# A change to a kernel

A Trainium2 kernel in Tile for eight cores. Each change is traced through the code before it is run; then its result is given, and at the end why.

## The inputs

From the reference program:

~~~python
D_MODEL = 1024
BATCH = 1
SEQ = 256
DEPTH = 2
GRID_W = 64
CTX_LEN = 256
RET_HEADS = 4
RET_DK = 128
RET_DV = 256
RET_CHUNK = 128
RET_GAMMA_EXP0 = 5
NA_HEADS = 8
NA_DH = 64
NA_KH_MAX = 8
NA_KW = 16
FOU_GROUPS = 4
FOU_DG = 128
N_BRANCH = 3
D_FF = 2816
ROPE_BASE = 10000.0
LN_EPS = 1e-6
RET_QK_W = RET_HEADS * RET_DK
RET_V_W = RET_HEADS * RET_DV
NA_W = NA_HEADS * NA_DH
FOU_W = FOU_GROUPS * FOU_DG
SPLIT_SIZES = (RET_QK_W, RET_QK_W, RET_V_W, RET_V_W, NA_W, NA_W, NA_W, FOU_W, N_BRANCH * D_MODEL)
SPLIT_POINTS = tuple(sum(SPLIT_SIZES[:i + 1]) for i in range(len(SPLIT_SIZES) - 1))
D_IN = sum(SPLIT_SIZES)
DEEPNORM_ALPHA = (2 * DEPTH) ** 0.25
DEEPNORM_BETA = (8 * DEPTH) ** -0.25
kernel_name = 'hybrid_retention_natten_fnet_prefix_trunk'
~~~

The reference program's inputs, by name, type and shape, before any split over the cores:

~~~text
x: bfloat16 [1, 256, 1024]
c: bfloat16 [1, 1024]
ctx: bfloat16 [1, 256, 1024]
c_ctx: bfloat16 [1024]
ada_w: bfloat16 [2, 1024, 9216]
ada_b: bfloat16 [2, 9216]
ln_w: bfloat16 [2, 3, 1024]
ln_b: bfloat16 [2, 3, 1024]
ffa_w1: bfloat16 [2, 1024, 2816]
ffa_w3: bfloat16 [2, 1024, 2816]
ffa_w2: bfloat16 [2, 2816, 1024]
mix_w_in: bfloat16 [2, 1024, 8192]
ret_decay_logit: bfloat16 [2, 2, 4]
ret_gn_w: bfloat16 [2, 1024]
ret_gn_b: bfloat16 [2, 1024]
ret_w_out: bfloat16 [2, 1024, 1024]
na_rpb: bfloat16 [2, 8, 15, 31]
na_w_out: bfloat16 [2, 512, 1024]
fou_w_out: bfloat16 [2, 512, 1024]
mix_w_o: bfloat16 [2, 1024, 1024]
ffb_w1: bfloat16 [2, 1024, 2816]
ffb_w3: bfloat16 [2, 1024, 2816]
ffb_w2: bfloat16 [2, 2816, 1024]
~~~

## The kernel

This version passes the check below. Parts that the changes do not touch are left out, as marked.

~~~python
import numpy as np
import ml_dtypes
from concourse import mybir
import concourse.bass as bass
bf = mybir.dt.bfloat16
f32 = mybir.dt.float32
i32 = mybir.dt.int32
ALU = mybir.AluOpType
ACTF = mybir.ActivationFunctionType
G = [list(range(8))]
C8 = ("core_a", "core_b", "hbm")
ALPHA = float(4 ** 0.25)
EPS = 1e-6
NBF = ml_dtypes.bfloat16
def input_shard_spec():
    return {
        "c": (None, C8),
        "c_ctx": (C8,),
        "ada_w": (None, C8, None),
        "ffa_w1": (None, None, C8),
        "ffa_w3": (None, None, C8),
        "ffa_w2": (None, C8, None),
# ... lines 23 to 34 left out
def _tables():
    p = np.arange(128)
    T = {}
# ... lines 38 to 53 left out
    ang = 2 * np.pi * np.outer(p, p) / 128.0
    sc = 1.0 / np.sqrt(256.0 * 128.0)
    cd = np.stack([np.cos(ang) * sc, -np.sin(ang) * sc], 1)
    T["dftd"] = cd.reshape(128, 2, 2, 64).transpose(0, 2, 1, 3).reshape(128, 2, 128)
    msk = np.full((128, 2, 256), -1e30)
    for qt in range(2):
        for pp in range(128):
            c = pp % 64
            st = min(max(c - 8, 0), 48)
            for i in range(4):
                msk[pp, qt, i * 64 + st : i * 64 + st + 16] = 0.0
    T["msk"] = msk
    m = (np.arange(2)[None, :] * 128 + p[:, None])[:, :, None]
    T["expo"] = n[None, None, :] - m
    order = ["ident", "rot", "cs", "dftn", "msk", "expo"]
    A = {"all": np.concatenate([T[k].reshape(128, -1) for k in order], 1), "dftd": T["dftd"]}
    return {k: np.ascontiguousarray(v.astype(NBF)) for k, v in A.items()}
NTB = 2816
def kernel(tc, ins, outs):
    nc = tc.nc
    V, S, PE, GP, SY = nc.vector, nc.scalar, nc.tensor, nc.gpsimd, nc.sync
    T = {k: nc.inline_tensor(v, name="tb_" + k) for k, v in _tables().items()}
    pid = SY.partition_id()
    from contextlib import ExitStack
    es = ExitStack()
    with es:
        cst = es.enter_context(tc.sbuf_pool(name="cst", bufs=1))
        wp = es.enter_context(tc.sbuf_pool(name="wp", bufs=2))
        ap = es.enter_context(tc.sbuf_pool(name="ap", bufs=2))
        sp = es.enter_context(tc.sbuf_pool(name="sp", bufs=2))
        pm = es.enter_context(tc.psum_pool(name="pm", bufs=4))
        py = es.enter_context(tc.psum_pool(name="py", bufs=2))
        pz = es.enter_context(tc.psum_pool(name="pz", bufs=1))
        class Driver:
            def __init__(self):
                self.gens, self.now, self.done = [], 0, set()
            def add(self, prio, gen):
                self.gens.append([prio, 0 if not self.gens else self.now, None, gen])
                self.gens.sort(key=lambda g: g[0])
            def run(self):
                while self.gens:
                    for g in self.gens:
                        if g[2] is not None and g[2] in self.done:
                            g[1], g[2] = max(g[1], self.now), None
                    free = [g for g in self.gens if g[2] is None]
                    ready = [g for g in free if g[1] <= self.now]
                    if not ready:
                        self.now = min(g[1] for g in free)
                        continue
                    g = ready[0]
                    try:
                        r = next(g[3])
                    except StopIteration:
                        self.gens.remove(g)
                        continue
                    if isinstance(r, str):
                        g[2] = r
                    else:
                        self.now += r[0]
                        g[1] = self.now + r[1]
        D = Driver()
        cnt = [0]
        def nm(s):
            cnt[0] += 1
            return f"{s}{cnt[0]}"
        def ptile(shape, dt=f32):
            return pm.tile(shape, dt, tag="mm", name=nm("mm"))
        def stile(shape, dt, tag, bufs=None):
            if bufs:
                return sp.tile(shape, dt, tag=tag, name=nm(tag), bufs=bufs)
            return sp.tile(shape, dt, tag=tag, name=nm(tag))
        cv = cst.tile([128, 2], bf, name="cv")
        S.dma_start(out=cv[:, 0:1], in_=ins["c"].rearrange("a p -> p a"))
        S.dma_start(out=cv[:, 1:2], in_=ins["c_ctx"].rearrange("(p a) -> p a", a=1))
        tb = cst.tile([128, NTB], bf, name="tb")
        ident = tb[:, 0:128]
        S.dma_start(out=ident, in_=T["all"][:, 0:128])
        pkb = cst.tile([72, 2, 128], bf, name="pkb")
        S.dma_start(out=pkb[:], in_=ins["ada_b"].rearrange("l (m p) -> m l p", p=128))
        DEPTH = 3
        chain = []
        def bulk(out, in_):
            i = SY.dma_start(out=out, in_=in_)
            if len(chain) >= DEPTH:
                tc.add_manual_dep(
                    i.ins,
                    chain[-DEPTH].ins.name,
                    mybir.DependencyInfo(mybir.DependencyClass.Sync, mybir.DependencyReason.DATA),
                    reason="bulk loads in turn",
                )
            chain.append(i)
        ada = {}
        def load_ada(l, q):
            t = wp.tile([128, 3072], bf, tag="ada", name=nm("ada"), bufs=2)
            for e in range(2):
                bulk(t[:, e * 1536 : e * 1536 + 1536], ins["ada_w"][l, :, 3072 * q + e * 1536 : 3072 * q + e * 1536 + 1536])
            ada[l, q] = t
        def load_ffn(w1, w3, w2, l):
            a = wp.tile([128, 8, 352], bf, tag="w1", name=nm("w1"), bufs=2)
            for e in range(2):
                bulk(a[:, 4 * e : 4 * e + 4], ins[w1][l, 512 * e : 512 * e + 512].rearrange("(k p) c -> p k c", p=128))
            b = wp.tile([128, 8, 352], bf, tag="w3", name=nm("w3"), bufs=2)
            for e in range(2):
                bulk(b[:, 4 * e : 4 * e + 4], ins[w3][l, 512 * e : 512 * e + 512].rearrange("(k p) c -> p k c", p=128))
            c = wp.tile([128, 3, 1024], bf, tag="w2", name=nm("w2"), bufs=2)
            for e in range(2):
                bulk(c[:, e, :], ins[w2][l, 128 * e : 128 * e + 128])
            bulk(c[0:96, 2, :], ins[w2][l, 256:352])
            return a, b, c
        NW = 1344
        O_RQ, O_RK, O_RG, O_G, O_NQ, O_V = 0, 128, 256, 384, 768, 896
        def load_mix(l):
            t = wp.tile([128, 8, NW], bf, tag="win", name=nm("win"), bufs=1)
            src = ins["mix_w_in"][l]
            hd = pid // 2
            def seg(o, off, w):
                bulk(t[:, :, o : o + w], src[:, bass.ds(off, w)].rearrange("(k p) c -> p k c", p=128))
# ... lines 171 to 181 left out
            wr = wp.tile([128, 8, 128], bf, tag="wr", name=nm("wr"))
            bulk(wr[:], ins["ret_w_out"][l].rearrange("(k p) c -> p k c", p=128))
            wn = wp.tile([128, 8, 128], bf, tag="wn", name=nm("wn"))
            bulk(wn[0:64], ins["na_w_out"][l].rearrange("(k p) c -> p k c", p=64))
            bulk(wn[64:128], ins["fou_w_out"][l].rearrange("(k p) c -> p k c", p=64))
            wo = wp.tile([128, 1024], bf, tag="wo", name=nm("wo"))
# ... lines 188 to 191 left out
        for st, nme in ((0, "x"), (1, "ctx")):
            t = ap.tile([128, 2, 1024], bf, tag=f"rv{st}", name=nm("xrow"), bufs=1)
            xrow.append(t)
        bulk(xrow[0][:], ins["x"][0].rearrange("(a p) d -> p a d", p=128))
        Wa0 = load_ffn("ffa_w1", "ffa_w3", "ffa_w2", 0)
        bulk(xrow[1][:], ins["ctx"][0].rearrange("(a p) d -> p a d", p=128))
        xo = cst.tile([64, 1024], bf, name="xo")
        for st, nme in ((0, "x"), (1, "ctx")):
            SY.dma_start(out=xo[32 * st : 32 * st + 32, :], in_=ins[nme][0, bass.ds(pid * 32, 32), :])
        load_ada(0, 1)
        pk = cst.tile([104, 128], bf, name="pk")
# ... lines 203 to 206 left out
        lg = cst.tile([1, 4], bf, name="lg")
        S.dma_start(out=lg[:], in_=ins["ret_decay_logit"].rearrange("l d h -> h (l d)"))
        bulk(tb[:, 128:NTB], T["all"][:, 128:NTB])
        dftd = cst.tile([128, 128], bf, name="dftd")
# ... lines 211 to 213 left out
        dftn = tb[:, 768:1792].rearrange("p (a b) -> p a b", a=2)
        msk = tb[:, 1792:2304].rearrange("p (a b) -> p a b", a=2)
        expo = tb[:, 2304:2816]
        onesb = cst.tile([128, 32], bf, name="onesb")
        V.memset(onesb[:], 1.0)
        mhalf = cst.tile([128, 2], f32, name="mhalf")
        V.memset(mhalf[:], -0.5)
        idf = cst.tile([128, 128], f32, name="idf")
        V.tensor_copy(idf[:], ident)
        one1 = cst.tile([1, 128], bf, name="one1")
        V.memset(one1[:], 1.0)
        onef = cst.tile([1, 32], f32, name="onef")
        V.memset(onef[:], 1.0)
        epsf = cst.tile([1, 2], f32, name="epsf")
        V.memset(epsf[:, 0:1], EPS)
        V.memset(epsf[:, 1:2], 0.0)
        cf = cst.tile([128, 2], f32, name="cf")
        S.activation(cf[:], cv[:], ACTF.Tanh, scale=0.5)
        cf2 = cst.tile([128, 2], f32, name="cf2")
        V.scalar_tensor_tensor(cf2[:], cf[:], 1.0, cv[:], ALU.add, ALU.mult)
        cb = cst.tile([128, 4], bf, name="cb")
        V.tensor_scalar(cb[:, 0:2], cf2[:], 0.5, None, ALU.mult)
        V.scalar_tensor_tensor(cb[:, 2:4], cf2[:], 0.5, cb[:, 0:2], ALU.mult, ALU.subtract)
        pkT = cst.tile([128, 104], f32, name="pkT")
        abT = cst.tile([128, 2, 72], f32, name="abT")
        def load_ab():
            pt2 = pm.tile([128, 2, 72], bf, tag="mm", name=nm("pl"))
            for l in range(2):
                PE.transpose(pt2[:, l, :], pkb[:, l, :], ident[0:72, 0:72])
            V.tensor_copy(abT[:], pt2[:])
        def load_params():
            pt = pm.tile([128, 104], bf, tag="mm", name=nm("pl"))
            PE.transpose(pt[:, 0:100], pk[0:100, :], ident[0:100, 0:100])
            V.tensor_copy(pkT[:, 0:100], pt[:, 0:100])
        def lnw(l, j):
            return pkT[:, (l * 3 + j) * 8 : (l * 3 + j) * 8 + 8]
        def lnb(l, j):
            return pkT[:, 48 + (l * 3 + j) * 8 : 48 + (l * 3 + j) * 8 + 8]
        mods = [cst.tile([128, 9, 8, 2], f32, name=f"mods{l}") for l in range(2)]
        def ada_part(l, j0, j1, mul=None):
            n = (j1 - j0) * 16
            ps = pm.tile([128, 24, 4], f32, tag="mm", name=nm("pl"))
            for b in range(j0 * 8, j1 * 8):
                PE.matmul(ps[:, b - j0 * 8, :], ada[l, j0 // 3][:, (b - j0 * 8) * 128 : (b - j0 * 8) * 128 + 128], cb[:], start=True, stop=True)
            yield 700, 300
            mp = stile([128, n], f32, "mp", 1)
            pc = stile([128, n // 2, 2], f32, "mc", 1)
            V.tensor_copy(pc[:], ps[:, :, 0:2])
            V.tensor_tensor(mp[:].rearrange("p (b v) -> p b v", v=2), pc[:], ps[:, :, 2:4], ALU.add)
            rc = stile([128, 8, n], f32, "mr", 1)
            with tc.collective(replica_groups=G, shared_outs=[rc[:]], sems=1, stream="m") as cc:
                (r,) = cc.sems
                inc = cc.remote_dma_broadcast_einops(rc[:], mp[:], remote_sem=r, repeat="R p f -> S p R f")
                cc.wait_inc(r, inc, acquire=[rc[:]])
            yield 0, 4000
            mv = mods[l][:, j0:j1].rearrange("p j t v -> p (j t) v")
            mv1 = mods[l][:, j0:j1].rearrange("p j t v -> p (j t v)")
            V.tensor_reduce(mv1, rc[:].rearrange("p r f -> p f r"), mybir.AxisListType.X, ALU.add)
            V.tensor_tensor(mv, mv, abT[:, l, j0 * 8 : j1 * 8].unsqueeze(2).to_broadcast([128, n // 2, 2]), ALU.add)
            for j in range(j0, j1):
                q = mods[l][:, j]
                if j % 3 == 1:
                    V.tensor_scalar(q, q, 1.0, None, ALU.add)
                elif j % 3 == 2:
                    V.tensor_scalar(q, q, 0.5 if j == 5 else 0.25, None, ALU.mult)
            D.done.add(f"mods{l}{j0 // 3}")
        def bc(v, w=32):
            return v.unsqueeze(2).to_broadcast([128, 8, w])
        def bcr(v, w=32):
            return v.unsqueeze(1).to_broadcast([128, 8, w])
        IS_D = 1.0 / 1024.0
        LNC = {}
        def prep_ln():
            w, b = pkT[:, 0:48], pkT[:, 48:96]
            C = cst.tile([128, 48, 8], bf, name="lnc")
            V.memset(C[:, :, 0], -IS_D)
            V.memset(C[:, :, 4], IS_D)
            V.tensor_scalar(C[:, :, 1], w, IS_D, None, ALU.mult)
            V.scalar_tensor_tensor(C[:, :, 2], w, 2 * IS_D, w, ALU.mult, ALU.mult)
            V.scalar_tensor_tensor(C[:, :, 3], w, 2 * IS_D, b, ALU.mult, ALU.mult)
            V.scalar_tensor_tensor(C[:, :, 5], w, IS_D, w, ALU.mult, ALU.mult)
            V.tensor_scalar(C[:, :, 6], b, IS_D, None, ALU.mult)
            V.scalar_tensor_tensor(C[:, :, 7], b, IS_D, b, ALU.mult, ALU.mult)
            ps = pm.tile([128, 384], f32, tag="mm", name=nm("pl"))
            PE.matmul(ps[0:32, :], onesb[:], C[:].rearrange("p a c -> p (a c)"), start=True, stop=True)
            Q = cst.tile([32, 6, 8], f32, name="lnq")
            V.tensor_reduce(Q[:], ps[0:32, :].rearrange("p (a t c) -> p a c t", a=6, t=8), mybir.AxisListType.X, ALU.add)
            K = cst.tile([32, 6, 6], f32, name="lnk")
            V.tensor_copy(K[:, :, 0], Q[:, :, 1])
            V.tensor_copy(K[:, :, 1], Q[:, :, 5])
            V.tensor_copy(K[:, :, 2], Q[:, :, 3])
            V.tensor_copy(K[:, :, 3], Q[:, :, 6])
            V.tensor_scalar(K[:, :, 4], Q[:, :, 6], 2.0, None, ALU.mult)
            sq = stile([32, 6], f32, "lsq", 1)
            V.tensor_tensor(sq[:], Q[:, :, 6], Q[:, :, 6], ALU.mult)
            V.scalar_tensor_tensor(K[:, :, 5], Q[:, :, 7], EPS, sq[:], ALU.add, ALU.subtract)
            for i in range(6):
                LNC[i // 3, i % 3] = (C[:, 8 * i : 8 * i + 8], K[:, i])
        cvT = cst.tile([128, 8, 2, 6], f32, name="cvT")
        cvB = cst.tile([128, 8, 2, 32], bf, name="cvB")
        V.memset(cvB[:], 0.0)
        CVS = {}
        def prep_cv(l, jn, nxt):
            c = cvT[:]
            bw = lnw(l, jn).unsqueeze(2).to_broadcast([128, 8, 2])
            bb = lnb(l, jn).unsqueeze(2).to_broadcast([128, 8, 2])
            if nxt is None:
                GP.memset(c[:, :, :, 0:4], 0.0)
                GP.tensor_copy(c[:, :, :, 4], bw)
                GP.tensor_copy(c[:, :, :, 5], bb)
            else:
                sc, sh = mods[nxt[0]][:, 3 * nxt[1] + 1], mods[nxt[0]][:, 3 * nxt[1]]
                GP.tensor_tensor(c[:, :, :, 0], sc, bw, ALU.mult)
                GP.tensor_tensor(c[:, :, :, 1], sc, bb, ALU.mult)
                GP.tensor_copy(c[:, :, :, 2], sc)
                GP.tensor_copy(c[:, :, :, 3], sh)
                GP.tensor_scalar(c[:, :, :, 4], bw, ALPHA, None, ALU.mult)
                GP.tensor_scalar(c[:, :, :, 5], bb, ALPHA, None, ALU.mult)
            V.tensor_copy(cvB[:, :, :, 0:6], c)
            V.tensor_tensor(cvB[:, :, :, 6:12], c, cvB[:, :, :, 0:6], ALU.subtract)
            V.tensor_copy(cvB[:, :, :, 12:18], cvB[:, :, :, 0:6])
            yield 0, 2000
            CV = wp.tile([64, 1024], bf, tag="cv", name=nm("cv"), bufs=2)
            pt = pm.tile([64, 1024], bf, tag="mm", name=nm("pl"))
            for t in range(8):
                PE.transpose(pt[:, t * 128 : t * 128 + 128], cvB[:, t].rearrange("p a b -> p (a b)"), ident)
            S.activation(CV[:], pt[:], ACTF.Copy)
            CVS[l, jn] = CV
            D.done.add(f"cv{l}{jn}")
            yield 500, 0
        def rowsum(z):
            zz = stile([128, 8, 2, 32], bf, "zz")
            V.tensor_copy(zz[:, :, 0, :], z)
            S.activation(zz[:, :, 1, :], z, ACTF.Square)
            return zz
        CF = []
        for st in range(2):
            t = cst.tile([32, 4, 6], f32, name=f"cf{st}")
            V.memset(t[:], 0.0)
            V.memset(t[:, 1, 3:4], 1.0)
            V.memset(t[:, 3, 5:6], 1.0)
            CF.append(t)
        CB = [cst.tile([32, 4, 18], bf, name=f"cb{st}") for st in range(2)]
        def gather_h(st, mine):
            h = ap.tile([128, 8, 8, 32], bf, tag=f"h{st}", name=nm("h"), bufs=1)
            with tc.collective(replica_groups=G, shared_outs=[h[:]], sems=1, stream=f"h{st}") as cc:
                (r,) = cc.sems
                inc = cc.remote_dma_broadcast_einops(h[:], mine[:], remote_sem=r, repeat="R p k n -> S p k R n")
                cc.wait_inc(r, inc, acquire=[h[:]])
            return h
        def first_norm(st):
            xr = xrow[st]
            bs = stile([128, 2, 2, 6], f32, "fbs", 1)
            mv = stile([128, 2, 2], f32, "fmv", 1)
            for a in range(2):
                for e in range(2):
                    V.bn_stats(bs[:, a, e], xr[:, a, e * 512 : e * 512 + 512])
                V.bn_aggr(mv[:, a], bs[:, a])
            ve = stile([128, 2], f32, "ve")
            V.tensor_scalar(ve[:], mv[:, :, 1], EPS, None, ALU.add)
            rr = stile([128, 2], f32, "gr")
            GP.tensor_tensor(rr[:], ve[:], mhalf[:], ALU.pow)
            nb = stile([128, 1], f32, "fnb")
            V.scalar_tensor_tensor(nb[:], mv[:, 1, 0:1], -1.0, rr[:, 1:2], ALU.mult, ALU.mult)
            xn = ap.tile([128, 2, 1024], bf, tag=f"src{st}", name=nm("xn"), bufs=1)
            S.activation(xn[:, 1], xr[:, 1], ACTF.Identity, scale=rr[:, 1:2], bias=nb[:])
            V.tensor_scalar(xn[:, 0], xr[:, 0], mv[:, 0, 0:1], rr[:, 0:1], ALU.subtract, ALU.mult)
            out = []
            for q in range(2):
                pt = ptile([128, 4, 256], bf)
                for t in range(4):
                    for a in range(2):
                        PE.transpose(pt[:, t, a * 128 : a * 128 + 128], xn[:, a, (4 * q + t) * 128 : (4 * q + t) * 128 + 128], ident)
                out.append(pt)
            return out
        def first_h(st, pts):
            h = ap.tile([128, 8, 8, 32], bf, tag=f"h{st}", name=nm("h"), bufs=1)
            for t in range(8):
                o = h[:, t].rearrange("p r n -> p (r n)")
                i = pts[t // 4][:, t % 4, :]
                a, b = mods[0][:, 1, t, st : st + 1], mods[0][:, 0, t, st : st + 1]
                if t % 2:
                    S.activation(o, i, ACTF.Identity, scale=a, bias=b)
                else:
                    V.tensor_scalar(o, i, a, b, ALU.mult, ALU.add)
            return h
        def resid0(st, s):
            u = stile([128, 256], f32, f"u{st}", 1)
            V.tensor_scalar(u[:].rearrange("p (a b) -> p a b", a=8), s, ALPHA, None, ALU.mult)
            ps = pz.tile([128, 256], f32, tag=f"z{st}", name=nm("pz"))
            PE.matmul(ps[:], idf[:], u[:], start=True, stop=False)
            return ps
        def rows_of(st, g, pt):
            o = 32 * st
            c, b = CF[st][:, g : g + 2], CB[st]
            V.tensor_copy(b[:, g : g + 2, 0:12].rearrange("p g (a c) -> p g a c", a=2), c.unsqueeze(2).to_broadcast([32, 2, 2, 6]))
            V.tensor_tensor(b[:, g : g + 2, 12:18], c, b[:, g : g + 2, 0:6], ALU.subtract)
            for e in range(2):
                PE.matmul(pt[o : o + 18, e * 32 : e * 32 + 32], b[:, g + e, :], ident[0:32, 0:32], start=True, stop=True)
            rc = stile([64, 64], bf, f"rc{st}{g}", 1)
            V.tensor_copy(rc[o : o + 18, :], pt[o : o + 18, 0:64])
            return rc[o : o + 18, :]
        def boundary(st, src, ps, l, jn, nxt):
            rv = ap.tile([128, 8, 8, 32], bf, tag=f"rv{st}", name=nm("rv"), bufs=1)
            with tc.collective(replica_groups=G, shared_outs=[rv[:]], sems=1, stream=f"r{st}") as cc:
                (r,) = cc.sems
                inc = cc.remote_dma_broadcast_einops(rv[:], src[:], remote_sem=r, rearrange="R p S k n -> S p R k n")
# ... lines 421 to 429 left out
            yield 900, 900
            yield f"cv{l}{jn}"
            C, K = LNC[l, jn]
            CV = CVS[l, jn][32 * st : 32 * st + 18]
            cf = CF[st]
            pt = pm.tile([128, 256], f32, tag="mm", name=nm("pl"))
# ... lines 436 to 440 left out
            yield 450, 0
            sm = stile([32, 6], f32, "st")
            V.tensor_copy(sm[:], pt[0:32, 0:6])
            v = stile([32, 1], f32, "vr")
            V.scalar_tensor_tensor(v[:], sm[:, 0:1], sm[:, 0:1], sm[:, 4:5], ALU.mult, ALU.subtract, reverse1=True)
            GP.tensor_tensor(cf[:, 2, 4:5], v[:], mhalf[0:32, 0:1], ALU.pow)
            r0 = cf[:, 2, 4:5]
            if nxt is not None:
                uaq = stile([32, 3], f32, "uaq")
                V.scalar_tensor_tensor(uaq[:], K[:, 0:3], sm[:, 0:1], sm[:, 1:4], ALU.mult, ALU.add)
                pp = stile([32, 4], f32, "ppq")
                V.scalar_tensor_tensor(pp[:, 0:1], uaq[:, 1:2], sm[:, 0:1], sm[:, 5:6], ALU.mult, ALU.add)
                V.scalar_tensor_tensor(pp[:, 2:3], uaq[:, 0:1], K[:, 4:5], uaq[:, 2:3], ALU.mult, ALU.subtract, reverse1=True)
                V.scalar_tensor_tensor(pp[:, 1:2], uaq[:, 0:1], uaq[:, 0:1], pp[:, 0:1], ALU.mult, ALU.subtract, reverse1=True)
                V.tensor_scalar(pp[:, 3:4], pp[:, 1:2], r0, pp[:, 2:3], ALU.mult, ALU.add)
                v2 = stile([32, 2], f32, "v2")
                V.tensor_scalar(v2[:, 0:1], pp[:, 3:4], r0, K[:, 5:6], ALU.mult, ALU.add)
                GP.tensor_tensor(cf[:, 1, 1:2], v2[:, 0:1], mhalf[0:32, 0:1], ALU.pow)
                V.scalar_tensor_tensor(v2[:, 1:2], uaq[:, 0:1], r0, K[:, 3:4], ALU.mult, ALU.add)
            V.tensor_tensor(cf[:, 3, 4:5], r0, sm[:, 0:1], ALU.mult)
            h = None
            if nxt is not None:
                r2 = cf[:, 1, 1:2]
                V.tensor_scalar(cf[:, 0:2, 0], cf[:, 2:4, 4], r2, None, ALU.mult)
                V.tensor_scalar(cf[:, 1, 2:3], v2[:, 1:2], r2, -1.0, ALU.mult, ALU.mult)
                yield 0, 4000
                rc = rows_of(st, 0, pm.tile([128, 64], f32, tag="mm", name=nm("pl")))
                yield 60, 350
                P = ptile([128, 8, 64])
                for t in range(8):
                    PE.matmul(P[:, t, :], CV[:, t * 128 : t * 128 + 128], rc, start=True, stop=True)
                a = stile([128, 8, 32], f32, "ma", 1)
                V.tensor_tensor(a[:], z, P[:, :, 0:32], ALU.mult)
                mine = ap.tile([128, 8, 32], bf, tag=f"mine{st}", name=nm("mine"))
                V.tensor_tensor(mine[:], a[:], P[:, :, 32:64], ALU.add)
                h = gather_h(st, mine)
                t_h = D.now + 4400
            else:
                yield 0, 1000
            rc = rows_of(st, 2, pm.tile([128, 64], f32, tag="mm", name=nm("pl")))
            yield 500, 350
            if nxt is None:
                P = ptile([128, 8, 64])
                for t in range(8):
                    PE.matmul(P[:, t, :], CV[:, t * 128 : t * 128 + 128], rc, start=True, stop=True)
                a = stile([128, 8, 32], f32, "ma", 1)
                V.tensor_tensor(a[:], z, P[:, :, 0:32], ALU.mult)
                yield 400, 1000
                fb = stile([128, 8, 32], bf, "fb", 1)
                V.tensor_tensor(fb[:], a[:], P[:, :, 32:64], ALU.add)
                return fb, None
            P = ptile([128, 8, 32])
            for t in range(8):
                PE.matmul(P[:, t, :], CV[:, t * 128 : t * 128 + 128], rc[:, 0:32], start=True, stop=True)
            u = stile([128, 256], f32, f"u{st}", 1)
            V.tensor_tensor(u[:].rearrange("p (a b) -> p a b", a=8), z, P[:], ALU.mult)
            yield 400, 1200
            ps = pz.tile([128, 256], f32, tag=f"z{st}", name=nm("pz"))
            PE.matmul(ps[:], idf[:], u[:], start=True, stop=False)
            for t in range(8):
                PE.matmul(ps[:, t * 32 : t * 32 + 32], CV[:, t * 128 : t * 128 + 128], rc[:, 32:64], start=False, stop=False)
            yield 700, max(0, t_h - D.now - 700)
            return ps, h
        evc = [0]
        def proj_out(st, lhs, rhs, nk, gate):
            src = ap.tile([128, 8, 8, 32], bf, tag=f"src{st}", name=nm("src"), bufs=1)
            for t2 in range(4):
                ps = py.tile([128, 2, 256], f32, tag="py", name=nm("py"))
                for q in range(2):
                    t = t2 * 2 + q
                    for k in range(nk):
                        PE.matmul(ps[:, q, :], lhs(k, t), rhs(k), start=(k == 0), stop=(k == nk - 1))
                for q in range(2):
                    t = t2 * 2 + q
                    o = src[:, :, t, :]
                    i = ps[:, q, :].rearrange("p (s n) -> p s n", s=8)
                    g = gate[:, t : t + 1]
                    if t % 4 != 3:
                        S.activation(o, i, ACTF.Copy, scale=g)
                    else:
                        V.tensor_scalar(o, i, g, None, ALU.mult)
                yield 2 * nk * 107, 0
            yield 0, 800
            return src
        def ffn(st, h, W, gate):
            w1, w3, w2 = W
            gt = stile([128, 3, 256], bf, f"g{st}", 1)
            for m in range(3):
                mw = 128 if m < 2 else 96
                ps = ptile([128, 2, 256])
                for wi, w in ((0, w1), (1, w3)):
                    for k in range(8):
                        PE.matmul(ps[0:mw, wi, :], w[:, k, m * 128 : m * 128 + mw], h[:, k].rearrange("p r n -> p (r n)"), start=(k == 0), stop=(k == 7))
                th = stile([128, 256], f32, "th", 2)
                S.activation(th[0:mw], ps[0:mw, 0, :], ACTF.Tanh, scale=0.5)
                u = stile([128, 256], f32, "u")
                V.scalar_tensor_tensor(u[0:mw], th[0:mw], 1.0, ps[0:mw, 0, :], ALU.add, ALU.mult)
                V.tensor_tensor(gt[0:mw, m, :], u[0:mw], ps[0:mw, 1, :], ALU.mult)
                yield 16 * 107, (1100 if m == 2 else 0)
            def kw(k):
                return 128 if k < 2 else 96
            return (yield from proj_out(
                st,
                lambda k, t: w2[0 : kw(k), k, t * 128 : t * 128 + 128],
                lambda k: gt[0 : kw(k), k, :],
                3,
                gate,
            ))
        DMX = [None, None]
        DMC = [None, None]
        BIAS = [None, None]
        def prep_masks():
            ps = pm.tile([128, 4], f32, tag="mm", name=nm("pl"))
            PE.matmul(ps[:], one1[:], lg[:], start=True, stop=True)
            lgv = cst.tile([128, 4], f32, name="lgv")
            V.tensor_copy(lgv[:], ps[:])
            ab = cst.tile([128, 4], f32, name="lab")
            S.activation(ab[:], lgv[:], ACTF.Abs)
            ex = cst.tile([128, 4], f32, name="lex")
            S.activation(ex[:], ab[:], ACTF.Exp, scale=-1.0)
            ln = cst.tile([128, 4], f32, name="lln")
            S.activation(ln[:], ex[:], ACTF.Ln, bias=1.0)
            gl = cst.tile([128, 4], f32, name="lgl")
            V.scalar_tensor_tensor(gl[:], lgv[:], 0.0, ln[:], ALU.min, ALU.subtract)
            lsc = cst.tile([128, 1], f32, name="lsc")
            V.memset(lsc[:], float(-0.5 * np.log(128.0)))
            for l in range(2):
                lf, lb = gl[:, 2 * l : 2 * l + 1], gl[:, 2 * l + 1 : 2 * l + 2]
                nb = cst.tile([128, 3], f32, name=f"nb{l}")
                V.tensor_scalar(nb[:, 0:1], lb, -1.0, None, ALU.mult)
                V.scalar_tensor_tensor(nb[:, 1:2], lf, 256.0, lsc[:], ALU.mult, ALU.add)
                V.scalar_tensor_tensor(nb[:, 2:3], lb, 256.0, lsc[:], ALU.mult, ALU.add)
                t0 = wp.tile([128, 512], f32, tag="mk0", name=nm("mk"), bufs=1)
                V.tensor_scalar(t0[:], expo, 0.0, lf, ALU.max, ALU.mult)
                t1 = wp.tile([128, 512], f32, tag="mk1", name=nm("mk"), bufs=1)
                V.tensor_scalar(t1[:], expo, 0.0, nb[:, 0:1], ALU.min, ALU.mult)
                V.tensor_tensor(t1[:], t1[:], t0[:], ALU.add)
                dx = cst.tile([128, 2, 256], bf, name=f"dmx{l}")
                S.activation(dx[:].rearrange("p a b -> p (a b)"), t1[:], ACTF.Exp, bias=lsc[:])
                t2 = wp.tile([128, 512], f32, tag="mk0", name=nm("mk"), bufs=1)
                S.activation(t2[:], expo, ACTF.Exp, bias=nb[:, 1:2], scale=lf)
                t3 = wp.tile([128, 512], f32, tag="mk1", name=nm("mk"), bufs=1)
                S.activation(t3[:], expo, ACTF.Exp, bias=nb[:, 2:3], scale=nb[:, 0:1])
                dc = cst.tile([128, 2, 256], bf, name=f"dmc{l}")
                V.tensor_tensor(dc[:].rearrange("p a b -> p (a b)"), t2[:], t3[:], ALU.add)
                DMX[l], DMC[l] = dx, dc
        def prep_bias():
            rt = cst.tile([14, 128], bf, name="rpbt")
            V.memset(rt[:], 0.0)
            for l in range(2):
                S.dma_start(out=rt[7 * l : 7 * l + 7, 48:79], in_=ins["na_rpb"][l, 0, 4:11, :])
            scr0 = nc.dram_tensor("rpb_scr0", [14, 128], bf)
            scr = nc.dram_tensor("rpb_scr", [14, 64, 128], bf)
            SY.dma_start(out=scr0[:, :], in_=rt[:])
            SY.dma_start(out=scr[:, :, :], in_=scr0[:, :].unsqueeze(1).to_broadcast([14, 64, 128]))
            base = scr[:, :, :]
            for l in range(2):
                bt = wp.tile([128, 2, 256], bf, tag="braw", name=nm("braw"))
                for r in range(4):
                    off = (7 * l + 3 - r) * 64 * 128 + 63
                    src = bass.AP(base.tensor, off, [[127, 64], [64 * 128, 4], [1, 64]])
                    SY.dma_start(
                        out=bt[64 * (r % 2) : 64 * (r % 2) + 64, r // 2, :].rearrange("p (i c) -> p i c", i=4),
                        in_=src,
                    )
                b = cst.tile([128, 2, 256], bf, name=f"bias{l}")
                V.tensor_tensor(b[:], bt[:], msk[:], ALU.add)
                BIAS[l] = b
        def mixer_proj(st, l, h, win, full):
            R = {}
            lv = lambda o, k: win[:, k, o : o + 128]
            def mm(o, ps):
                for k in range(8):
                    PE.matmul(ps, lv(o, k), h[:, k].rearrange("p r n -> p (r n)"), start=(k == 0), stop=(k == 7))
            key = f"{st}"
            kr = ap.tile([128, 2, 256], f32, tag="qk" + key, name=nm("qk"), bufs=1)
            ps = ptile([128, 2, 256])
            if full:
                mm(O_RQ, ps[:, 0, :])
            mm(O_RK, ps[:, 1, :])
            if full:
                S.activation(kr[:], ps[:], ACTF.Copy)
            else:
                S.activation(kr[:, 1], ps[:, 1], ACTF.Copy)
            R["qk"] = kr
            yield (1700 if full else 860), 0
            vw = 448 if full else 320
            vt = ap.tile([128, 2, 448], bf, tag="v" + key, name=nm("v"), bufs=1)
            for nt in range(2):
                ps = ptile([128, 448])
                for k in range(8):
                    PE.matmul(ps[:, 0:vw], h[:, k, 4 * nt : 4 * nt + 4].rearrange("p r n -> p (r n)"), win[:, k, O_V : O_V + vw], start=(k == 0), stop=(k == 7))
                if nt == 0:
                    S.activation(vt[:, nt, 0:vw], ps[:, 0:vw], ACTF.Copy)
                else:
                    V.tensor_copy(vt[:, nt, 0:vw], ps[:, 0:vw])
                yield (1500 if full else 1100), 0
                if st == 0 and nt == 0:
                    p2 = ptile([128, 512])
                    PE.matmul(p2[:], rotf[:], kr[:].rearrange("p a b -> p (a b)"), start=True, stop=True)
                    a = stile([128, 2, 256], f32, "ob", 1)
                    V.tensor_tensor(a[:], p2[:].rearrange("p (a b) -> p a b", a=2), cs[:, 1, :].unsqueeze(1).to_broadcast([128, 2, 256]), ALU.mult)
                    V.tensor_tensor(kr[:], kr[:], cs[:, 0, :].unsqueeze(1).to_broadcast([128, 2, 256]), ALU.mult)
                    V.tensor_tensor(kr[:], kr[:], a[:], ALU.add)
                    yield 860, 0
            R["v"] = vt
            nqk = ap.tile([64, 2, 256], bf, tag="nqk" + key, name=nm("nqk"), bufs=1)
            ps = ptile([128, 256])
            mm(O_NQ, ps[:])
            V.tensor_copy(nqk[:, 1, :], ps[64:128, :])
            if full:
                V.tensor_scalar(nqk[:, 0, :], ps[0:64, :], 0.125, None, ALU.mult)
            R["nqk"] = nqk
            yield 860, 0
            def gates():
                ps = ptile([128, 256])
                mm(O_RG, ps[:])
                th = stile([128, 256], f32, "th", 2)
                S.activation(th[:], ps[:], ACTF.Tanh, scale=0.5)
                sg = ap.tile([128, 256], f32, tag="sg" + key, name=nm("sg"), bufs=1)
                V.scalar_tensor_tensor(sg[:], th[:], 1.0, ps[:], ALU.add, ALU.mult)
                R["sg"] = sg
                D.done.add(f"sg{l}{st}")
                yield 860, 0
                tg = ap.tile([128, 3, 256], bf, tag="tg" + key, name=nm("tg"), bufs=1)
                for b in range(3):
                    ps = ptile([128, 256])
                    mm(O_G + 128 * b, ps[:])
                    S.activation(tg[:, b, :], ps[:], ACTF.Tanh, scale=0.5)
                    yield 860, 0
                R["tg"] = tg
                D.done.add(f"tg{l}{st}")
            if full:
                D.add(1 + 2 * st, gates())
            D.done.add(f"R{l}{st}")
            return R
        def gather_o(st, om, w):
            ro = ap.tile([128, 8, 256], bf, tag=f"ro{w}", name=nm("ro"), bufs=1)
            with tc.collective(replica_groups=G, shared_outs=[ro[:]], sems=1, stream=f"o{w}") as cc:
                (r,) = cc.sems
                inc = cc.remote_dma_broadcast_einops(ro[:], om[:], remote_sem=r, repeat="R p n -> S p R n")
                cc.wait_inc(r, inc, acquire=[ro[:]])
            return ro
        def mixer_core(st, l, R, RC):
            omr = ap.tile([128, 256], bf, tag=f"omr{st}", name=nm("omr"), bufs=1)
            omn = ap.tile([128, 256], bf, tag=f"omn{st}", name=nm("omn"), bufs=1)
            srcs = [(R, DMX[l])] + ([(RC, DMC[l])] if RC is not None else [])
            ats = []
            for Q, dm in srcs:
# ... lines 690 to 692 left out
                at = stile([128, 2, 256], bf, "at", 4)
                V.tensor_tensor(at[:], ps[:], dm[:], ALU.mult)
                ats.append((at, Q["v"]))
                yield 860, 0
            nk = 512 if RC is not None else 256
            pT = stile([128, 4, 256], bf, "pT", 1)
            pns = []
            for qt in range(2):
# ... lines 701 to 714 left out
                V.tensor_scalar(pn[:, 0:nk], pe_[:, 0:nk], rs[:], None, ALU.mult)
                pns.append(pn)
                yield 400, 0
            po = ptile([128, 2, 256])
# ... lines 719 to 733 left out
            gr = stile([128, 2], f32, "gr")
            GP.tensor_tensor(gr[:], ve[:], mhalf[:], ALU.pow)
            on = stile([128, 2, 128], bf, "on", 1)
            for nt in range(2):
# ... lines 738 to 773 left out
        def mixer_out(st, l, ro, R, W, gate):
# ... lines 775 to 796 left out
            yield 0, 900
            return (yield from proj_out(st, lambda k, t: wo[:, t * 128 : t * 128 + 128], lambda k: y[:], 1, gate))
        X, CX = 0, 1
        rotf = cst.tile([128, 128], f32, name="rotf")
        ps = [None, None]
        Wa = [Wa0, None]
        Wb = [None, None]
        Wm = [None, None]
        RR = {}
        res = {}
        def gate(l, j, st):
            return mods[l][:, 3 * j + 2, :, st]
        def start_residual():
            pxt = pm.tile([128, 8, 64], bf, tag="mm", name="pxt")
            for t in range(8):
                PE.transpose(pxt[:, t, :], xo[:, t * 128 : t * 128 + 128], ident[0:64, 0:64])
            for st in range(2):
                ps[st] = resid0(st, pxt[:, :, st * 32 : st * 32 + 32])
        def stream(st):
            if st == CX:
                yield 0, 9000
            pts = first_norm(st)
            yield 1800, 0
            yield "mods00"
            h = first_h(st, pts)
            yield 0, 1500
            for l in range(2):
                src = yield from ffn(st, h, Wa[l], gate(l, 0, st))
                pz_, h = yield from boundary(st, src, ps[st], l, 0, (l, 1))
                yield f"mixw{l}"
                R = RR[l, st] = yield from mixer_proj(st, l, h, Wm[l][0], l == 0 or st == X)
                if st == CX and l == 1:
                    return
                yield f"masks"
                if st == X:
                    yield f"R{l}{CX}"
                    while (l, CX) not in RR:
                        yield 0, 100
                ro = yield from mixer_core(st, l, R, RR[l, CX] if st == X else None)
                src = yield from mixer_out(st, l, ro, R, Wm[l], gate(l, 1, st))
                ps[st], h = yield from boundary(st, src, pz_, l, 1, (l, 2))
                src = yield from ffn(st, h, Wb[l], gate(l, 2, st))
                ps[st], h = yield from boundary(st, src, ps[st], l, 2, (1, 0) if l == 0 else None)
            res["out"] = ps[st]
        def aux():
            load_ab()
            yield from ada_part(0, 0, 3)
            start_residual()
            Wm[0] = load_mix(0)
            load_ada(0, 2)
            load_params()
            prep_ln()
            yield 500, 0
            yield from ada_part(0, 3, 6)
            yield from prep_cv(0, 0, (0, 1))
            V.tensor_copy(rotf[:], rot)
            Wb[0] = load_ffn("ffb_w1", "ffb_w3", "ffb_w2", 0)
            load_ada(1, 0)
            Wa[1] = load_ffn("ffa_w1", "ffa_w3", "ffa_w2", 1)
            load_ada(1, 1)
            D.done.add("mixw0")
            yield 0, 6000
            prep_masks()
            prep_bias()
            D.done.add("masks")
            yield 0, 4000
            yield from ada_part(0, 6, 9)
            yield from prep_cv(0, 1, (0, 2))
            load_ada(1, 2)
            yield 0, 20000
            yield from ada_part(1, 0, 3)
            yield from prep_cv(0, 2, (1, 0))
            yield 0, 10000
            Wm[1] = load_mix(1)
            D.done.add("mixw1")
            Wb[1] = load_ffn("ffb_w1", "ffb_w3", "ffb_w2", 1)
            yield from ada_part(1, 3, 6)
            yield from prep_cv(1, 0, (1, 1))
            yield 0, 10000
            yield from ada_part(1, 6, 9)
            yield from prep_cv(1, 1, (1, 2))
            yield from prep_cv(1, 2, None)
        D.add(0, stream(X))
        D.add(2, stream(CX))
        D.add(-1, aux())
        ET = mybir.EngineType
        with tc.manual_schedule(engines={ET.PE, ET.Pool}):
            D.run()
        fb = res["out"]
        pt = pm.tile([32, 8, 128], bf, tag="mm", name="pt")
        for t in range(8):
            PE.transpose(pt[:, t, :], fb[:, t, :], ident)
        fr = stile([32, 1024], bf, "pT", 1)
        V.tensor_copy(fr[:], pt[:].rearrange("p a b -> p (a b)"))
        fo = wp.tile([32, 8, 1024], bf, tag="win", name="fo", bufs=1)
        with tc.collective(replica_groups=G, shared_outs=[fo[:]], sems=1, stream="h0") as cc:
            (r,) = cc.sems
            inc = cc.remote_dma_broadcast_einops(fo[:], fr[:], remote_sem=r, repeat="R p f -> S p R f")
            cc.wait_inc(r, inc, acquire=[fo[:]])
        SY.dma_start(out=outs[0][0].rearrange("(r p) d -> p r d", p=32), in_=fo[:])
~~~

## The check

Each version is built for the chip and then run in the instruction-level simulator with its race detector on. The run must end, and the outputs must be finite and agree with the reference within bounds. A version can fail by a data race, a semaphore race, a deadlock, NaN or inf, wrong values, a read of memory that it has not written, or a refusal by the build. The simulator fills memory that was never written with NaN and refuses most reads of bytes that still belong to an earlier tile. Tile gives a tile its slot at its first write; tiles of one tag take their slots in the order in which the code first writes them, while other ready work may be reordered; a deadlock over slots is found when the kernel is built.

## Change 1, to the kernel above

~~~diff
--- before.py
+++ after.py
@@ -318,17 +318,17 @@
             bw = lnw(l, jn).unsqueeze(2).to_broadcast([128, 8, 2])
             bb = lnb(l, jn).unsqueeze(2).to_broadcast([128, 8, 2])
             if nxt is None:
-                GP.memset(c[:, :, :, 0:4], 0.0)
-                GP.tensor_copy(c[:, :, :, 4], bw)
-                GP.tensor_copy(c[:, :, :, 5], bb)
+                V.memset(c[:, :, :, 0:4], 0.0)
+                V.tensor_copy(c[:, :, :, 4], bw)
+                V.tensor_copy(c[:, :, :, 5], bb)
             else:
                 sc, sh = mods[nxt[0]][:, 3 * nxt[1] + 1], mods[nxt[0]][:, 3 * nxt[1]]
-                GP.tensor_tensor(c[:, :, :, 0], sc, bw, ALU.mult)
-                GP.tensor_tensor(c[:, :, :, 1], sc, bb, ALU.mult)
-                GP.tensor_copy(c[:, :, :, 2], sc)
-                GP.tensor_copy(c[:, :, :, 3], sh)
-                GP.tensor_scalar(c[:, :, :, 4], bw, ALPHA, None, ALU.mult)
-                GP.tensor_scalar(c[:, :, :, 5], bb, ALPHA, None, ALU.mult)
+                V.tensor_tensor(c[:, :, :, 0], sc, bw, ALU.mult)
+                V.tensor_tensor(c[:, :, :, 1], sc, bb, ALU.mult)
+                V.tensor_copy(c[:, :, :, 2], sc)
+                V.tensor_copy(c[:, :, :, 3], sh)
+                V.tensor_scalar(c[:, :, :, 4], bw, ALPHA, None, ALU.mult)
+                V.tensor_scalar(c[:, :, :, 5], bb, ALPHA, None, ALU.mult)
             V.tensor_copy(cvB[:, :, :, 0:6], c)
             V.tensor_tensor(cvB[:, :, :, 6:12], c, cvB[:, :, :, 0:6], ALU.subtract)
             V.tensor_copy(cvB[:, :, :, 12:18], cvB[:, :, :, 0:6])
@@ -562,6 +562,7 @@
             S.activation(ln[:], ex[:], ACTF.Ln, bias=1.0)
             gl = cst.tile([128, 4], f32, name="lgl")
             V.scalar_tensor_tensor(gl[:], lgv[:], 0.0, ln[:], ALU.min, ALU.subtract)
+            yield 100, 2000
             lsc = cst.tile([128, 1], f32, name="lsc")
             V.memset(lsc[:], float(-0.5 * np.log(128.0)))
             for l in range(2):
@@ -575,16 +576,21 @@
                 t1 = wp.tile([128, 512], f32, tag="mk1", name=nm("mk"), bufs=1)
                 V.tensor_scalar(t1[:], expo, 0.0, nb[:, 0:1], ALU.min, ALU.mult)
                 V.tensor_tensor(t1[:], t1[:], t0[:], ALU.add)
+                yield 100, 1500
                 dx = cst.tile([128, 2, 256], bf, name=f"dmx{l}")
                 S.activation(dx[:].rearrange("p a b -> p (a b)"), t1[:], ACTF.Exp, bias=lsc[:])
                 t2 = wp.tile([128, 512], f32, tag="mk0", name=nm("mk"), bufs=1)
                 S.activation(t2[:], expo, ACTF.Exp, bias=nb[:, 1:2], scale=lf)
+                yield 100, 1500
                 t3 = wp.tile([128, 512], f32, tag="mk1", name=nm("mk"), bufs=1)
                 S.activation(t3[:], expo, ACTF.Exp, bias=nb[:, 2:3], scale=nb[:, 0:1])
+                yield 100, 1500
                 dc = cst.tile([128, 2, 256], bf, name=f"dmc{l}")
                 V.tensor_tensor(dc[:].rearrange("p a b -> p (a b)"), t2[:], t3[:], ALU.add)
                 DMX[l], DMC[l] = dx, dc
-        def prep_bias():
+                yield 100, 1500
+        def prep_bias1():
+            raw = []
             rt = cst.tile([14, 128], bf, name="rpbt")
             V.memset(rt[:], 0.0)
             for l in range(2):
@@ -603,8 +609,11 @@
                         out=bt[64 * (r % 2) : 64 * (r % 2) + 64, r // 2, :].rearrange("p (i c) -> p i c", i=4),
                         in_=src,
                     )
+                raw.append(bt)
+            yield 100, 12000
+            for l in range(2):
                 b = cst.tile([128, 2, 256], bf, name=f"bias{l}")
-                V.tensor_tensor(b[:], bt[:], msk[:], ALU.add)
+                V.tensor_tensor(b[:], raw[l][:], msk[:], ALU.add)
                 BIAS[l] = b
         def mixer_proj(st, l, h, win, full):
             R = {}
@@ -856,8 +865,8 @@
             load_ada(1, 1)
             D.done.add("mixw0")
             yield 0, 6000
-            prep_masks()
-            prep_bias()
+            yield from prep_masks()
+            yield from prep_bias1()
             D.done.add("masks")
             yield 0, 4000
             yield from ada_part(0, 6, 9)
@@ -880,7 +889,7 @@
         D.add(2, stream(CX))
         D.add(-1, aux())
         ET = mybir.EngineType
-        with tc.manual_schedule(engines={ET.PE, ET.Pool}):
+        with tc.manual_schedule(engines={ET.PE, ET.Pool, ET.DVE, ET.Activation}):
             D.run()
         fb = res["out"]
         pt = pm.tile([32, 8, 128], bf, tag="mm", name="pt")
~~~

### Trace

1. Hunks in order.
 - `prep_cv`: nine writes of `cvT` move from `GP` to `V`.
 - `prep_masks` becomes a generator with yields around tags `mk0` and `mk1` (bufs=1).
 - `prep_bias` becomes `prep_bias1`: both `braw` tiles are kept in `raw`, one yield of 12000 follows, then the two adds.
 - `aux`: both calls become `yield from`.
 - `manual_schedule`: adds `ET.DVE` and `ET.Activation` to PE and Pool, so those queues now keep the code's order.

2. `prep_cv` operands. `c` is fp32 SBUF [128,8,2,6]; `bw` and `bb` are broadcasts of `pkT` (fp32 SBUF); `sc` and `sh` are slices of `mods` (fp32 SBUF). All start at partition 0, so the two-quadrant rule does not apply, and no operand is in PSUM. `V.tensor_copy(cvB[:, :, :, 0:6], c)` reads the result; all of 0:6 is written in both branches. Closed: legal and initialised.

3. Names and generators. `prep_masks` and `prep_bias1` contain yields and are driven by `yield from`. `D.done.add("masks")` still comes after both, so `DMX`, `DMC` and `BIAS` are set before a stream passes `yield f"masks"`. `raw[l]` is appended before use, and `braw` takes wp's default of two slots, so both tiles can live together.

4. `mk0`/`mk1`. For l=0: t0 and t1 are written; t0 is last read by the add into t1; t1 is last read by the `dx` activation. t2 and t3 follow those reads in code order. For l=1, t0 follows the `dc` add that reads t2. Only aux uses these tags. Every release stands earlier in code order, so this closes.

5. What in-order DVE and ACT demand. Ordinary read-after-write edges follow code order and cannot form a cycle. A slot edge can: the first write of a new tile waits for all accessors of the old one. If another generator issues those accessors later in code order, an in-order queue may stop in front of the instructions that would free it. The question is which tiles stay live over a yield while another generator writes the same tag.

6. Short-lived tags. `th`, `u`, `st`, `vr`, `uaq`, `ppq`, `v2` and `ob` are written and last read between two yields. `rc{st}{g}`, `g{st}` and `mine{st}` belong to one stream, and so does `u{st}` after aux's `start_residual`. `mp`, `mc` and `mr` belong to aux. `ma` is held over a yield only at `nxt is None`; CX has returned by then, because X waits for `R1{CX}` first. Closed. For `zz`, `pT` and `on` the deciding lines of `boundary` and `mixer_core` are left out.

7. `mm`, four slots. At the start: `load_ab` (freed), ada `ps` held over a yield, X's two `pts` held until `mods00`. At now=6500 aux reads its data, then `pxt`, `load_params` and `prep_ln` pass through the remaining two slots, each freed before the next needs it. When CX holds two `pts`, X in `ffn` or `proj_out` holds none over a yield and aux holds at most one. The printed part of this count closes.

8. `cv`, bufs=2. `CV = wp.tile([64, 1024], bf, tag="cv", ..., bufs=2)` is first written by `S.activation(CV[:], pt[:], ACTF.Copy)`, now in order on ACT. Each CV up to (1,0) is read by both streams' `boundary`, the last two by X's alone. The order is (0,0), (0,1), (0,2), (1,0), (1,1), (1,2), so the third needs (0,0) released by X and CX, and the last needs (1,0) released by X and CX. `prep_cv` waits for no stream; only delays in aux space the writes.

9. First trip, by the Driver. Aux yields 700,300; X's `first_norm` takes now to 2500; `mods00` is set at 6500; CX wakes at 11500. CV(0,0) is written near 16100. X's `boundary(0,0)` ends at 36200. Mask yields run through about 42100; CX's `boundary(0,0)` ends near 55300. Masks finish near 58100, the 12000 of `prep_bias1` included. CV(0,2) comes well after that. Closed for this tile.

10. Middle trip. From 58100: 4000, then `ada_part(0,6,9)` (700+300+4000) and 2000 put CV(0,1) near 70000. Then 20000 plus about 7000 put CV(0,2) near 98000, and 10000 plus about 7000 put CV(1,0) near 115500. CX must have left `boundary(0,1)` by the last of these. About 45000 units separate it from CV(0,1), and one boundary costs about 13700, so this appears to close.

11. Last trips. From CV(1,0): 500, 10000, `ada_part(1,6,9)` about 5000, and 2000 put CV(1,1) near 134000. Then 500 and 2000 put CV(1,2) near 136500. It reuses the slot of (1,0), so CX's `boundary(1,0)` should have issued its last CV matmuls by then.

12. When does CX get there? X and CX both wait on `cv02`, near 98000. If CX is already waiting, the remainder of `boundary(0,2)` is at least 450+4000+410+4400, giving about 107300. CX's `ffn` costs at least 5136+1100+2568+800, about 9600, but X, of higher priority, runs its own `ffn` with about 7700 busy units at the same time. CX's `ffn` therefore ends near 125000. `boundary(1,0)` then needs about 2600+1800+450+4000+410+850 and a further yield before its last CV reads, near 136300 in the favourable case. Nearly any lag of CX behind X moves that past 136500. CX trails X by design: it wakes at 11500, and its first boundary ended about 19000 later than X's.

13. Consequence if CX is late. ACT stops at the CV(1,2) copy. The pending `pt` keeps one `mm` slot. X in layer 1 issues `S.activation(kr[:], ps[:], ACTF.Copy)` behind it, so X's PSUM tiles also stay full and PE, in order, stops at an `mm` slot. CX's remaining `boundary(1,0)` matmuls stand behind that PE work, or its `ffn` activations behind the ACT stop; these are exactly what must free CV(1,0). That closes a cycle. With ACT unordered, the copy could be moved later, so the loop did not exist. With ACT listed in `manual_schedule`, nothing behind the copy in code order overtakes it.

14. Uncertainty. The yields of `mixer_core` and `mixer_out` are left out, so CX's exact position is an estimate. The favourable case leaves only about 200 units. Aux's own overshoot (up to about 1700 per yield, behind a long step) pushes the other way.

15. Remaining risks. No new DMA or remote semaphore is added, so races have no new source. Values are the same arithmetic. Space barely changes.

16. Weighing. The only fault with a traced mechanism is a slot cycle on `cv`: the last copy on in-order ACT against CX's later reads of CV(1,0). It is probable, not certain. The forecast is a deadlock found at the build; a pass would need CX to finish `boundary(1,0)` before aux reaches its last `prep_cv`.

Verdict before the run: it deadlocks (chance of passing: 42 in 100).

### Result

The version deadlocked.

~~~text
concourse.bass_interp.DeadlockException: Deadlock detected!
Tile cv427_2539 (needed by I-2549, InstActivation from kernel.py::340) is waiting for a slot of tag 'cv' of pool 'wp' (bufs=2); all of that tag's slots are held by cv363_2136, cv409_2442.
If the tiles on a line above must be live at the same time, raise bufs= for their tag or give some of them another tag.
Core 0, ins I-2586, InstActivation from kernel.py::535 deadlocked waiting for instruction I-2549, InstActivation from kernel.py::340 to start in instruction I-2586
Core 0, ins I-2588, InstTensorScalarPtr from kernel.py::537 deadlocked waiting for instruction I-2586, InstActivation from kernel.py::535 to complete in instruction I-2588
Core 0, ins I-2589, InstTensorTensor from kernel.py::538 deadlocked waiting for instruction I-2588, InstTensorScalarPtr from kernel.py::537 to complete in instruction I-2589
Core 0, ins I-2600, InstTensorTensor from kernel.py::473 deadlocked waiting for instruction I-2589, InstTensorTensor from kernel.py::538 to start in instruction I-2600
Core 0, ins I-2602, InstTensorTensor from kernel.py::475 deadlocked waiting for instruction I-2600, InstTensorTensor from kernel.py::473 to complete in instruction I-2602
Core 0, ins I-2606, InstRemoteDMABroadcastHostgenTriggerAnt from kernel.py::361 deadlocked waiting for instruction I-2602, InstTensorTensor from kernel.py::475 to complete in instruction I-2606
Core 0, ins I-2607, InstRemoteWaitInc from kernel.py::362 deadlocked waiting for instruction I-2606, InstRemoteDMABroadcastHostgenTriggerAnt from kernel.py::361 to complete in instruction I-2607
Core 0, ins I-2609, InstTensorCopy from kernel.py::409 deadlocked waiting for instruction I-2602, InstTensorTensor from kernel.py::475 to start in instruction I-2609
Core 0, ins I-2610, InstTensorTensor from kernel.py::410 deadlocked waiting for instruction I-2609, InstTensorCopy from kernel.py::409 to complete in instruction I-2610
Core 0, ins I-2611, InstMat
~~~

## Trying a fix

Steps 8, 12 and 13 found it: `cv427_2539` is likely CV(1,2), its slots held by CV(1,0) and CV(1,1), `cv363_2136` and `cv409_2442`. I-2586 in `ffn` stands behind I-2549. The repair is to place that copy after both streams' `boundary(1,0)`; the cut message ends at `InstMat`.

~~~diff
--- before.py
+++ after.py
@@ -885,4 +885,6 @@
             yield from ada_part(1, 6, 9)
             yield from prep_cv(1, 1, (1, 2))
+            yield f"R1{X}"
+            yield f"R1{CX}"
             yield from prep_cv(1, 2, None)
         D.add(0, stream(X))
~~~

`R10` and `R11` are set after each stream's `boundary(1,0)`, so every reader of CV(1,0) precedes the copy in code order. Both marks need only CV(1,0) and `mixw1`, already supplied, and X needs CV(1,2) only at its last boundary. No space is added and the earlier order stays. A second slot cycle in the left-out lines of the layer 1 mixer, hidden so far, is the main risk; it weighs less than the closed fault. Chance of passing: 82 in 100.

The patched version passed the check.

The run confirms the cure in the simulator's check; it was not run on a chip. Nothing before the last `prep_cv` moved, so the copy that failed was CV(1,2). "Both marks need only CV(1,0) and `mixw1`" is too narrow: earlier marks such as `masks` and `cv02` count too, all set before. CV(0,2), CV(1,0) and CV(1,1) still rest on delays and deserve waits.

## Why change 1 failed

The rule comes from the code plus the stated check: a first write waits until an old holder of its tag's slot is released. `prep_cv` waits for no stream, and an in-order queue lets nothing pass a stalled writer. Here the readers are PE matmuls, and they wait for ACT and DVE work that stands behind the copy. In the kernel before change 1, ACT and DVE were not listed in `manual_schedule`, so that work could be scheduled ahead of the copy.

On a chip. The build stops while the instructions are being ordered, so no program exists and nothing reaches a chip.

The trace in hindsight. Steps 5, 8 and 11 decided it: in-order ACT, two `cv` slots, and a last copy that needs the slot of CV(1,0).

Step 13 is not confirmed in one detail: "X in layer 1 issues `S.activation(kr[:], ps[:], ACTF.Copy)` behind it". The ACT instruction that the message prints behind the copy is the Tanh of `ffn`, followed by DVE work of a `boundary`; step 13 names `ffn` as an alternative. With the slots held by CV(1,0) and CV(1,1), CV(0,2) is already released and CV(1,0) is not, so these are one stream's layer 1 `ffn` and the other's `boundary(1,0)`. X therefore had not passed its own `boundary(1,0)` either: both streams still owed reads of CV(1,0), and step 13, which puts X already in `mixer_proj` and leaves only CX behind, has X too far ahead.

Recounted and right: 9604 for an `ffn`, 9260 for the rest of `boundary(0,2)`, 16136 for CV(0,0). Step 9's 58100 is wrong: aux is ready at 54218, and the masks finish there.

Steps 12 and 14 estimate CX's position through left-out yields of `mixer_core` and `mixer_out`. The pass of the patched version bears out step 10's closing for CV(1,0), though its numbers stay an estimate.

To carry over. When an engine is put into code order, take each tag whose tiles several generators read or write, and check that no reader of the slot being reused stands behind the new tile's first write in an in-order queue, or waits for anything that does. Issuing every reader before that write is enough where none of them waits for anything that stands behind it. Let an explicit wait prove it, not the spacing of delays.
